# Filler matmuls on the tensor engine around the recurrence tail, decode selection and early attention pairs

A Trainium2 kernel in raw Bass, reviewed for correctness before it was run.

## The reference

~~~python
import math
import jax, jax.numpy as jnp
from jax import lax
import numpy as np
D_MODEL = 1024
BATCH = 1
SEQ = 1024
DEPTH = 1
DEC_BATCH = 8
DEC_SEQ = 1
PAST_LEN = 8192
PAGE_SIZE = 128
D_MIX = D_MODEL
N_HEADS_A = 8
HEAD_DIM_A = 64
N_KV_A = 2
N_HEADS_IDX = 8
HEAD_DIM_IDX = 64
TOPK_MAX = 256
Q_BLOCK = 128
N_HEADS_R = 8
DK_R = 64
DV_R = (D_MIX - N_HEADS_A * HEAD_DIM_A) // N_HEADS_R
HGRN_CHUNK = 64
D_FF = 2816
LN_EPS = 1e-5
RMS_EPS = 1e-6
DN_ALPHA = (2 * DEPTH) ** 0.25
DN_BETA = (8 * DEPTH) ** -0.25
A_Q = N_HEADS_A * HEAD_DIM_A
A_KV = N_KV_A * HEAD_DIM_A
I_Q = N_HEADS_IDX * HEAD_DIM_IDX
I_K = HEAD_DIM_IDX
I_W = N_HEADS_IDX
R_QF = N_HEADS_R * DK_R
R_V = N_HEADS_R * DV_R
SPLIT_SIZES = (A_Q, A_KV, A_KV, I_Q, I_K, I_W, R_QF, R_QF, R_V, R_V)
SPLIT_POINTS = tuple(int(s) for s in np.cumsum(SPLIT_SIZES)[:-1])
D_IN = int(sum(SPLIT_SIZES))
kernel_name = "hymba_dsa_hgrn2_macaron_deepnorm_step"
F32 = jnp.float32
def layer_norm(x, g, b):
    x32 = x.astype(F32)
    mu = jnp.mean(x32, -1, keepdims=True)
    xc = x32 - mu
    var = jnp.mean(xc * xc, -1, keepdims=True)
    return (xc * lax.rsqrt(var + LN_EPS) * g.astype(F32) + b.astype(F32)).astype(x.dtype)
def swiglu(x, wg, wu, wd):
    return (jax.nn.silu(x @ wg) * (x @ wu)) @ wd
def ffn_sublayer(x, wg, wu, wd, g, b):
    return layer_norm(DN_ALPHA * x + 0.5 * swiglu(x, wg, wu, wd), g, b)
def split_projection(h, w_in):
    return jnp.split(h @ w_in, SPLIT_POINTS, axis=-1)
def gather_rows(rows, idx):
    return jax.vmap(lambda a, i: a[i])(rows, idx)
def indexer_scores(qi, wi, kidx, valid):
    logits = jnp.einsum('bqhd,bld->bqhl', qi.astype(F32), kidx.astype(F32)) * (HEAD_DIM_IDX ** -0.5)
    score = jnp.einsum('bqh,bqhl->bql', wi.astype(F32) * (N_HEADS_IDX ** -0.5), jax.nn.relu(logits))
    return jnp.where(valid, score, -jnp.inf)
def sparse_attend(q, k_sel, v_sel, valid):
    B, Q, H, DH = q.shape
    G = k_sel.shape[3]
    qg = q.astype(F32).reshape(B, Q, G, H // G, DH)
    s = jnp.einsum('bqgrd,bqkgd->bqgrk', qg, k_sel.astype(F32)) * (DH ** -0.5)
    s = jnp.where(valid[:, :, None, None, :], s, -jnp.inf)
    p = jax.nn.softmax(s, axis=-1)
    o = jnp.einsum('bqgrk,bqkgd->bqgrd', p, v_sel.astype(F32))
    return o.reshape(B, Q, H * DH).astype(q.dtype)
def hgrn_lower_bound(lb_param, layer):
    return jnp.cumsum(jax.nn.softmax(lb_param.astype(F32), axis=0), axis=0)[layer]
def hgrn2_recurrence(q, k, v, logf, s0, chunk):
    B, T, H, DK = q.shape
    DV = v.shape[-1]
    n = T // chunk
    def to_chunks(a):
        return a.reshape(B, n, chunk, H, a.shape[-1]).transpose(1, 0, 3, 2, 4)
    tri = jnp.tril(jnp.ones((chunk, chunk), bool))[None, None, :, :, None]
    def step(S, inp):
        qc, kc, vc, gc = inp
        b = jnp.cumsum(gc, axis=2)
        diff = b[:, :, :, None, :] - b[:, :, None, :, :]
        decay = jnp.exp(jnp.where(tri, diff, -jnp.inf))
        A = jnp.einsum('bhtd,bhsd,bhtsd->bhts', qc, kc, decay)
        o = jnp.einsum('bhts,bhse->bhte', A, vc) + jnp.einsum('bhtd,bhde->bhte', qc * jnp.exp(b), S)
        b_last = b[:, :, -1:, :]
        S = jnp.exp(b_last[:, :, 0, :])[..., None] * S + jnp.einsum('bhsd,bhse->bhde', kc * jnp.exp(b_last - b), vc)
        return S, o
    S, o = lax.scan(step, s0, (to_chunks(q), to_chunks(k), to_chunks(v), to_chunks(logf)))
    o = o.transpose(1, 0, 3, 2, 4).reshape(B, T, H, DV)
    return o, S
def hgrn2_branch(rq, rf, ri, rg, lb, norm_g, s0, chunk):
    B, T, _ = rq.shape
    f = lb + (1.0 - lb) * jax.nn.sigmoid(rf.astype(F32))
    logf = jnp.log(f)
    kk = 1.0 - f
    shp = (B, T, N_HEADS_R, DK_R)
    o, s_new = hgrn2_recurrence(rq.astype(F32).reshape(shp), kk.reshape(shp),
                                ri.astype(F32).reshape(B, T, N_HEADS_R, DV_R),
                                logf.reshape(shp), s0.astype(F32), chunk)
    o = o * lax.rsqrt(jnp.mean(o * o, -1, keepdims=True) + RMS_EPS)
    o = o.reshape(B, T, R_V) * norm_g.astype(F32) * jax.nn.silu(rg.astype(F32))
    return o.astype(rq.dtype), s_new.astype(rq.dtype)
def mixer_prompt(h, w_in, w_out, lb, norm_g):
    B, S, _ = h.shape
    q, k, v, qi, ki, wi, rq, rf, ri, rg = split_projection(h, w_in)
    q = q.reshape(B, S, N_HEADS_A, HEAD_DIM_A)
    k = k.reshape(B, S, N_KV_A, HEAD_DIM_A)
    v = v.reshape(B, S, N_KV_A, HEAD_DIM_A)
    qi = qi.reshape(B, S, N_HEADS_IDX, HEAD_DIM_IDX)
    n_sel = min(TOPK_MAX, S // 4)
    qbs = min(Q_BLOCK, S)
    nb = S // qbs
    key_pos = jnp.arange(S)
    def blocks(a):
        return a.reshape((B, nb, qbs) + a.shape[2:]).swapaxes(0, 1)
    def attend_block(args):
        q_b, qi_b, w_b, start = args
        pos = start + jnp.arange(qbs)
        valid = key_pos[None, :] <= pos[:, None]
        score = indexer_scores(qi_b, w_b, ki, valid[None])
        _, idx = lax.top_k(score, n_sel)
        flat = idx.reshape(B, qbs * n_sel)
        k_sel = gather_rows(k, flat).reshape(B, qbs, n_sel, N_KV_A, HEAD_DIM_A)
        v_sel = gather_rows(v, flat).reshape(B, qbs, n_sel, N_KV_A, HEAD_DIM_A)
        return sparse_attend(q_b, k_sel, v_sel, idx <= pos[None, :, None])
    starts = jnp.arange(nb, dtype=jnp.int32) * qbs
    o_attn = lax.map(attend_block, (blocks(q), blocks(qi), blocks(wi), starts))
    o_attn = o_attn.swapaxes(0, 1).reshape(B, S, A_Q)
    s0 = jnp.zeros((B, N_HEADS_R, DK_R, DV_R), F32)
    o_r, s_new = hgrn2_branch(rq, rf, ri, rg, lb, norm_g, s0, min(HGRN_CHUNK, S))
    m = jnp.concatenate([o_attn, o_r], axis=-1) @ w_out
    return m, k, v, ki, s_new
def mixer_sample(h, cache_k, cache_v, cache_kidx, state, page_table, w_in, w_out, lb, norm_g):
    B, T, _ = h.shape
    q, k, v, qi, ki, wi, rq, rf, ri, rg = split_projection(h, w_in)
    q = q.reshape(B, T, N_HEADS_A, HEAD_DIM_A)
    k = k.reshape(B, T, N_KV_A, HEAD_DIM_A)
    v = v.reshape(B, T, N_KV_A, HEAD_DIM_A)
    qi = qi.reshape(B, T, N_HEADS_IDX, HEAD_DIM_IDX)
    n_pages = page_table.shape[1]
    past = n_pages * PAGE_SIZE
    L = past + T
    n_sel = min(TOPK_MAX, L // 4)
    ki_past = cache_kidx[page_table].reshape(B, past, HEAD_DIM_IDX).astype(ki.dtype)
    ki_all = jnp.concatenate([ki_past, ki], axis=1)
    pos = past + jnp.arange(T)
    valid = jnp.arange(L)[None, :] <= pos[:, None]
    score = indexer_scores(qi, wi, ki_all, valid[None])
    _, idx = lax.top_k(score, n_sel)
    in_past = (idx < past)[..., None, None]
    pidx = jnp.minimum(idx, past - 1)
    phys = page_table[jnp.arange(B)[:, None, None], pidx // PAGE_SIZE]
    off = pidx % PAGE_SIZE
    nidx = jnp.clip(idx - past, 0, T - 1).reshape(B, T * n_sel)
    k_new = gather_rows(k, nidx).reshape(B, T, n_sel, N_KV_A, HEAD_DIM_A)
    v_new = gather_rows(v, nidx).reshape(B, T, n_sel, N_KV_A, HEAD_DIM_A)
    k_sel = jnp.where(in_past, cache_k[phys, off].astype(k.dtype), k_new)
    v_sel = jnp.where(in_past, cache_v[phys, off].astype(v.dtype), v_new)
    o_attn = sparse_attend(q, k_sel, v_sel, idx <= pos[None, :, None])
    o_r, s_new = hgrn2_branch(rq, rf, ri, rg, lb, norm_g, state, T)
    m = jnp.concatenate([o_attn, o_r], axis=-1) @ w_out
    return m, k, v, ki, s_new
def setup_inputs(seed: int = 0) -> dict:
    key = jax.random.key(seed)
    ks = jax.random.split(key, 32)
    n_pages = PAST_LEN // PAGE_SIZE
    n_used = DEC_BATCH * n_pages
    n_phys = n_used + max(1, n_used // 4)
    def nrm(k, shape, scale=1.0):
        return jax.random.normal(k, shape, F32) * scale
    def gain(k, shape):
        return 1.0 + 0.02 * jax.random.normal(k, shape, F32)
    page_table = jax.random.permutation(ks[0], n_phys)[:n_used].reshape(DEC_BATCH, n_pages).astype(jnp.int32)
    return {
        "x_prompt": nrm(ks[1], (BATCH, SEQ, D_MODEL)),
        "x_sample": nrm(ks[2], (DEC_BATCH, DEC_SEQ, D_MODEL)),
        "cache_k": nrm(ks[3], (DEPTH, n_phys, PAGE_SIZE, N_KV_A, HEAD_DIM_A)),
        "cache_v": nrm(ks[4], (DEPTH, n_phys, PAGE_SIZE, N_KV_A, HEAD_DIM_A)),
        "cache_kidx": nrm(ks[5], (DEPTH, n_phys, PAGE_SIZE, HEAD_DIM_IDX)),
        "state_hgrn": nrm(ks[6], (DEPTH, DEC_BATCH, N_HEADS_R, DK_R, DV_R), 0.5),
        "page_table": page_table,
        "w_in": nrm(ks[7], (DEPTH, D_MODEL, D_IN), D_MODEL ** -0.5),
        "w_out": nrm(ks[8], (DEPTH, D_MIX, D_MODEL), DN_BETA * D_MIX ** -0.5),
        "hgrn_lb": nrm(ks[9], (DEPTH + 1, R_QF)),
        "hgrn_norm_g": gain(ks[10], (DEPTH, R_V)),
        "ffn1_wg": nrm(ks[11], (DEPTH, D_MODEL, D_FF), D_MODEL ** -0.5),
        "ffn1_wu": nrm(ks[12], (DEPTH, D_MODEL, D_FF), D_MODEL ** -0.5),
        "ffn1_wd": nrm(ks[13], (DEPTH, D_FF, D_MODEL), DN_BETA * D_FF ** -0.5),
        "ffn2_wg": nrm(ks[14], (DEPTH, D_MODEL, D_FF), D_MODEL ** -0.5),
        "ffn2_wu": nrm(ks[15], (DEPTH, D_MODEL, D_FF), D_MODEL ** -0.5),
        "ffn2_wd": nrm(ks[16], (DEPTH, D_FF, D_MODEL), DN_BETA * D_FF ** -0.5),
        "ln1_g": gain(ks[17], (DEPTH, D_MODEL)),
        "ln1_b": nrm(ks[18], (DEPTH, D_MODEL), 0.02),
        "ln2_g": gain(ks[19], (DEPTH, D_MODEL)),
        "ln2_b": nrm(ks[20], (DEPTH, D_MODEL), 0.02),
        "ln3_g": gain(ks[21], (DEPTH, D_MODEL)),
        "ln3_b": nrm(ks[22], (DEPTH, D_MODEL), 0.02),
    }
def reference(x_prompt, x_sample, cache_k, cache_v, cache_kidx, state_hgrn, page_table,
              w_in, w_out, hgrn_lb, hgrn_norm_g,
              ffn1_wg, ffn1_wu, ffn1_wd, ffn2_wg, ffn2_wu, ffn2_wd,
              ln1_g, ln1_b, ln2_g, ln2_b, ln3_g, ln3_b):
    yp, ys = x_prompt, x_sample
    kp_l, vp_l, kip_l, sp_l = [], [], [], []
    ks_l, vs_l, kis_l, ss_l = [], [], [], []
    for l in range(DEPTH):
        lb = hgrn_lower_bound(hgrn_lb, l)
        hp = ffn_sublayer(yp, ffn1_wg[l], ffn1_wu[l], ffn1_wd[l], ln1_g[l], ln1_b[l])
        hs = ffn_sublayer(ys, ffn1_wg[l], ffn1_wu[l], ffn1_wd[l], ln1_g[l], ln1_b[l])
        mp, kp, vp, kip, sp = mixer_prompt(hp, w_in[l], w_out[l], lb, hgrn_norm_g[l])
        ms, ksn, vsn, kisn, ssn = mixer_sample(hs, cache_k[l], cache_v[l], cache_kidx[l], state_hgrn[l],
                                            page_table, w_in[l], w_out[l], lb, hgrn_norm_g[l])
        hp = layer_norm(DN_ALPHA * hp + mp, ln2_g[l], ln2_b[l])
        hs = layer_norm(DN_ALPHA * hs + ms, ln2_g[l], ln2_b[l])
        yp = ffn_sublayer(hp, ffn2_wg[l], ffn2_wu[l], ffn2_wd[l], ln3_g[l], ln3_b[l])
        ys = ffn_sublayer(hs, ffn2_wg[l], ffn2_wu[l], ffn2_wd[l], ln3_g[l], ln3_b[l])
        kp_l.append(kp); vp_l.append(vp); kip_l.append(kip); sp_l.append(sp)
        ks_l.append(ksn); vs_l.append(vsn); kis_l.append(kisn); ss_l.append(ssn)
    k_prompt = jnp.stack(kp_l)
    v_prompt = jnp.stack(vp_l)
    kidx_prompt = jnp.stack(kip_l)
    state_prompt = jnp.stack(sp_l)
    k_sample = jnp.stack(ks_l)
    v_sample = jnp.stack(vs_l)
    kidx_sample = jnp.stack(kis_l)
    state_sample = jnp.stack(ss_l)
    return (yp, ys, k_prompt, v_prompt, kidx_prompt, state_prompt, k_sample, v_sample, kidx_sample, state_sample)
_drawn_inputs = setup_inputs
def setup_inputs(seed=0):
    import zlib
    import numpy as np
    out = dict(_drawn_inputs(seed))
    spreads = {}
    factors = {'hgrn_norm_g': 23.426,
     'ln2_g': 2.817,
     'ln2_b': 2.911,
     'ln3_g': 7.572,
     'ln3_b': 7.774,
     'cache_k': 3.427,
     'cache_v': 2.736,
     'cache_kidx': 2.822}
    for name, (base, spread) in spreads.items():
        noise = np.random.default_rng([zlib.crc32(name.encode()), seed]).standard_normal(out[name].shape)
        drawn = base * np.exp(spread * noise) if base else spread * noise
        out[name] = __import__('jax').numpy.asarray(drawn.astype(out[name].dtype))
    for name, factor in factors.items():
        out[name] = (out[name] * factor).astype(out[name].dtype)
    return out
~~~

## The kernel before

This version passed the check below.

Parts that the change does not touch are left out, as marked.

~~~python
import math
from contextlib import ExitStack
import numpy as np
import concourse.bass as bass
from concourse import mybir
def build_decoder_step(nc, I, O):
    f32, u32, i32 = mybir.dt.float32, mybir.dt.uint32, mybir.dt.int32
    ALU, ACT, AX = mybir.AluOpType, mybir.ActivationFunctionType, mybir.AxisListType
    P = 128
    D = 1024
    DT = D // P
    SEQ, NB = 1024, 8
    TOK = SEQ + NB
    TG = 3
    TW = TOK // TG
    BLK = SEQ // P
    FF = 2816
    FT = FF // P
    SLAB = 256
    NSLAB = FF // SLAB
    H, HD, GRP = 8, 64, 2
    TOPK = 256
    PAGE, NPAGES, NPHYS = 128, 64, 640
    FIRST_TOPK = TOPK // P
    QB0, KB0, QI0, KI0, RQ0, RF0, RI0, RG0 = 0, 512, 768, 1280, 1352, 1864, 2376, 2888
    ALPHA = 2.0 ** 0.25
    LN_EPS, RMS_EPS = 1e-5, 1e-6
    NEG = -3.0e38
    MASKED = 1.0e30
    KSCALE = HD ** -0.5
    ctx = ExitStack()
    with ctx:
        def sb(name, shape, dt=f32):
            return ctx.enter_context(nc.sbuf_tensor(name, shape, dt))
        def sem(name):
            return ctx.enter_context(nc.semaphore(name))
        def dram(name, shape):
            return nc.dram_tensor(name, shape, f32, kind="Internal").ap()
        ACTS = sb("acts", [P, DT, TOK])
        BIG = sb("big", [P, FT * TOK])
        WEIGHTS = sb("weight_ring", [P, 4 * DT * SLAB + 4 * TOK + P])
        RING = WEIGHTS[:, 0:4 * DT * SLAB].rearrange("p (s c) -> p s c", s=4)
        TMP = WEIGHTS[:, 4 * DT * SLAB:]
        WD = sb("down_weights", [P, 2, FT * P])
        AUX = sb("aux", [P, 2048 + 258 + 512])
        PS = ctx.enter_context(nc.psum_tensor("ps", [P, 8, 512], f32))
        IDENT = sb("ident", [P, P])
        MEAN1 = sb("mean_ones", [P, P])
        HALF1 = sb("half_ones", [P, P])
        TRI = sb("tri", [P, P])
        ROW63 = sb("row63", [P, P])
        CAUSAL = AUX[:, 2306:2306 + 2 * P]
        LEVELS = sb("level_masks", [P, 7, P], mybir.dt.uint8)
        PARAMS = sb("params", [P, 6, DT])
        LB = sb("lower_bound", [P, 4, 4])
        BITS = sb("bits", [P, 33], u32)
        IOTA = AUX[:, 2562:2562 + TOPK]
        SLOT = sb("slot", [P, 2])
        CAND = sb("candidate", [P, 10], u32)
        FOUND = sb("found", [P, 10], u32)
        REJ = sb("rejected", [P, 10], u32)
        CNT = sb("counts", [P, 10])
        SMALL = sb("small", [P, 240])
        PGI = sb("page_ids", [P, 4], i32)
        PGX = sb("page_rows", [P, 8, 4], u32)
        GIDX = sb("gather_rows", [P, 16], u32)
        FP = FT // 2
        KH = DT // 2
        TQ, TH = TOK // 4, TOK // 2
        NQ = 5
        R0, R1 = WEIGHTS[:, 0:4096], WEIGHTS[:, 8224:12320]
        WDF = WD[:, :, :].rearrange("p s c -> p (s c)")
        GATE = BIG[:, 8256:12384].rearrange("p (f t) -> p f t", t=TOK)
        UP = WDF[:, 0:4128].rearrange("p (f t) -> p f t", t=TOK)
        REM = [x[:, 2:4, :] for x in (GATE, UP)]
        REST = [x.rearrange("p (k c) -> p k c", c=2 * P) for x in (AUX[:, 0:2048], BIG[:, 17028:19076])]
        PART = AUX[:, 2048:2048 + TQ]
        S1W, S2W = AUX[:, 1024:2048], AUX[:, 0:1024]
        IN_W = 1 << 20
        X_SUM = {6: 0, 7: IN_W + 6160, 4: 12384, 5: 14964}
        X_PART = {(1, 0): IN_W + 4096, (1, 1): IN_W + 4612, (1, 2): IN_W + 5128, (1, 3): IN_W + 5644,
# ... lines 82 to 88 left out
        def x_outer(o):
            if o in X_SUM:
                return x_memory(X_SUM[o], KH * TH).rearrange("p (k t) -> p k t", t=TH)
            return {1: ACTS[:, 0:KH, 0:TH], 2: ACTS[:, KH:DT, 0:TH], 3: ACTS[:, KH:DT, TH:TOK]}[o]
        def x_quarter(o, b, c):
            return x_outer(o)[:, 2 * b:2 * b + 2, TQ * c:TQ * c + TQ]
# ... lines 95 to 118 left out
        DOWN_OUTER = (1, 2, 7, 6, 4, 5, 3)
        DOWN_SLOT = {1: 0, 2: 1, 7: 2, 6: 1, 4: 0, 5: 1, 3: 2}
        ROWS_SLOT = {1: 0, 2: 1, 7: 2, 6: 1, 4: 2, 5: 1, 3: 0}
        D_W = [x.rearrange("p (f c) -> p f c", c=4 * P) for x in (WEIGHTS[:, 0:5632], WEIGHTS[:, 5632:11264], WDF)]
        D_H = [BIG[:, at:at + FP * TH].rearrange("p (f t) -> p f t", t=TH) for at in (0, 8256, 13932)]
        D_WSUM = {1: BIG[:, 20898:22178], 2: AUX[:, 0:1280], 3: AUX[:, 1280:2560]}
        D_HSUM = {1: BIG[:, 5676:6966], 2: BIG[:, 6966:8256], 3: BIG[:, 19608:20898]}
        D_REST = AUX[:, 2560:2560 + 2 * P]
# ... lines 127 to 143 left out
        LN_AT = [(TQ * i, TQ) for i in range(4)] * 2 + [(0, 2 * P), (2 * P, 2 * P)]
        LN_SET = (0, 0, 0, 0, 1, 1, 1, 1, 2, 2)
# ... lines 146 to 154 left out
        XIN = [BIG[:, at:at + D] for at in (0, D, 2 * D, 3 * D, 4 * D, 5676, 6700, 13408, 12384)]
        SCRAP = BIG[:, 19056:19056 + 6 * P]
        C4 = 4 * TOK
        QIT = BIG[:, 0:C4].rearrange("p (f t) -> p f t", t=TOK)
        QT = BIG[:, C4:2 * C4].rearrange("p (f t) -> p f t", t=TOK)
        RI = BIG[:, 2 * C4:2 * C4 + 4096].rearrange("p (b c) -> p b c", c=512)
        OTA, OTR = QIT, QT
        RG = BIG[:, 3 * C4:3 * C4 + 9 * 512].rearrange("p (b c) -> p b c", c=512)
# ... lines 163 to 165 left out
        KV = BIG[:, o_kv:o_kv + 9 * 256].rearrange("p (b c) -> p b c", c=256)
        assert o_kv + 9 * 256 <= FT * TOK
        XOUT = RING[:, 0, :].rearrange("p (u d) -> p u d", d=D)
        RAW0 = 4 * P
        RAW_ROWS = (P, P, P, P, NB)
        RAW_OUT = [BIG[:, 8256 + D * r:8256 + D * r + D] for r in range(5)]
        ROW_JUNK = TMP[:, 1536:1536 + D]
        LNG, LNB = RING[:, 1, 0:D], RING[:, 1, D:2 * D]
# ... lines 174 to 210 left out
        MIX = [[(w_in, QI0, 256)], [(w_in, QI0 + 256, 256)], [(w_in, KB0, 256)], [(w_in, KI0, 72)],
# ... lines 212 to 216 left out
        WOUT_SLOT = (0, 1, 2, 3)
        X_GROUP = (0, 0, 1, 1, 1, 2, 2, 2, 2)
        Y_BANK = [y % 3 for y in range(24)] + [3, 4, 5, 0, 1, 2, 3, 4]
# ... lines 220 to 226 left out
        OUTER = (1, 2, 6, 7, 4, 5, 3)
        STEPS_UP = [(m, 0, o) for m in range(2) for o in OUTER[:2]] + [(m, NQ, i) for m in range(2) for i in range(2)]
        STEPS_UP += [(m, 0, o) for m in range(2) for o in OUTER[2:]]
        STEPS_UP += [(m, q, o) for q in range(1, NQ) for m in range(2) for o in OUTER]
        NP = len(STEPS_UP) // 2
        UP_PAIR = {x: divmod(i, 2) for i, x in enumerate(STEPS_UP)}
        INNER = (1, 2, 6, 7, 5, 3, 4)
# ... lines 234 to 248 left out
        SU_AT = [sum(4 if STEPS_UP[2 * i][1] == NQ else 8 for i in range(p)) for p in range(NP + 1)]
# ... lines 250 to 254 left out
        X_ORDER = [(o, i) for i in (0, 1, 2, 3) for o in (1, 2)] + [5, 6, 7, 4]
# ... lines 256 to 266 left out
        FINAL = {2: (0, 0), 4: (1, 0), 5: (1, 1), 3: (0, 1)}
        SILU_ORDER = [(q, o) for m, q, o in STEPS_UP if m == 0 and (o in FINAL if q < NQ else o == 1)]
        H_ORDER = [(q, o) for m, q, o in STEPS_UP if m == 1 and (o in FINAL if q < NQ else o == 1)]
# ... lines 270 to 275 left out
        EPS = SMALL[:, 232:236]
        MIXER = True
        KX = TMP[:, 0:4096].rearrange("p (u c) -> p u c", c=1024)
        KD = BIG[:, 2 * C4 + 2304:2 * C4 + 3072].rearrange("p (u c) -> p u c", c=384)
        KXT = BIG[:, 3 * C4 + 2560:3 * C4 + 4608].rearrange("p (u c) -> p u c", c=1024)
        KREL = BIG[:, 3 * C4 + 1024:3 * C4 + 1536].rearrange("p (u c) -> p u c", c=2 * P)
        RELU = BIG[:, 3 * C4:3 * C4 + 2048].rearrange("p (u c) -> p u c", c=1024)
        QITOK = BIG[0:NB, 3 * C4 + 2048:3 * C4 + 2560].rearrange("p (h d) -> p h d", d=HD)
        QIPROD = BIG[0:NB, 3 * C4 + 2560:3 * C4 + 3072].rearrange("p (h d) -> p h d", d=HD)
        SCORE_AT = {b: P * sum(range(FIRST_TOPK + 1, b + 1)) for b in range(FIRST_TOPK, BLK)}
# ... lines 286 to 288 left out
        RIS = WDF[0:NB, o_wd:o_wd + 512]
        SEQ16 = WDF[:, o_wd:o_wd + 513]
        SDEC = WDF[:, o_wd + 516:o_wd + 516 + 516].rearrange("p (g k) -> p g k", k=PAGE + 1)
        SDECF = WDF[:, o_wd + 516:o_wd + 516 + 516]
        HD3 = WDF[:, o_wd + 1032:o_wd + 1128].rearrange("p (w t b) -> p w t b", w=3, t=4)
        QB = WDF[:, o_wd + 1128:o_wd + 1256].rearrange("p (r h b) -> p r h b", r=2, h=H)
        ONES16 = WDF[:, o_wd + 1256:o_wd + 1384]
        assert o_wd + 1384 <= 2 * FT * P
        KIW = AUX[:, 0:9 * 72].rearrange("p (b c) -> p b c", c=72)
        WIS = AUX[:, 648:648 + 72].rearrange("p (b h) -> p b h", h=H)
        WSEL = AUX[:, 720:784].rearrange("p (g b x) -> p g b x", g=4, b=2)
        PICK, WROW = AUX[:, 784:800], AUX[:, 800:804]
        QG = AUX[:, 804:932].rearrange("p (g x) -> p g x", g=4)
        JUNK = BIG[:, o_kv + 2304:o_kv + 2560].bitcast(mybir.dt.uint8)
        PASSED = {7: BIG[:, 0:1024], 6: BIG[:, 3 * TOK:3 * TOK + 896], 5: BIG[:, 3 * C4:3 * C4 + 768]}
        SEL = WEIGHTS[:, 0:3 * DT * SLAB].rearrange("p (u c) -> p u c", u=3)
        DRANK = SEL[:, 0, 0:516].rearrange("p (g k) -> p g k", k=PAGE + 1)
        DGT, DEQ, DRK = (SEL[:, 1, 516 * i:516 * i + 516] for i in range(3))
        DJUNK = SEL[:, 1, 1548:1548 + P]
        RESET = SEL[:, 2, 0:516]
        DONE_HOT = SEL[:, 2, 516:1540].rearrange("p (g r) -> p g r", r=TOPK)
        MASK_A, MASK_B = (WEIGHTS[:, 2 * DT * SLAB + 1024 * i:2 * DT * SLAB + 1024 * (i + 1)] for i in range(2))
        HK, HQ, HF = (BIG[:, TOK * i:TOK * (i + 1)] for i in range(3))
        SF, PF = TMP[:, 2048:3072], TMP[:, 3072:4096]
        LV = TMP[:, 0:2048].rearrange("p (u t) -> p u t", t=SEQ)
        KTOK = BIG[:, 3 * TOK:3 * TOK + SEQ].rearrange("p (c x) -> p c x", x=P)
        AT = AUX[:, 0:2048].rearrange("p (u c t) -> p u c t", u=2, c=BLK)
        SC = K3[:, 2, 0:9 * HD].rearrange("p (c e) -> p c e", e=HD)
        OSQ = BIG[:, 3 * TOK:3 * TOK + SEQ]
        OTOK = AUX[:, 0:1024].rearrange("p (u c) -> p u c", c=512)
        KS = BIG[:, 2 * C4:2 * C4 + 2048].rearrange("p (j c) -> p j c", c=P)
        VS = BIG[:, 2 * C4 + 2048:2 * C4 + 4096].rearrange("p (j c) -> p j c", c=P)
        KTD = TMP[:, 0:2056].rearrange("p (b c) -> p b c", c=TOPK + 1)
        SDD = TMP[:, 2056:2570].rearrange("p (r c) -> p r c", c=TOPK + 1)
        PTD = AUX[:, 0:512].rearrange("p (r u q h) -> p r u q h", r=2, u=2, q=4)
        PTN = AUX[0:1, 512:768].rearrange("p (r q h) -> p r q h", r=2, q=4)
        QD = AUX[:, 1024:2048].rearrange("p (r q c) -> p r q c", r=2, q=4)
        OD = K3[0:H, 1, 0:1024].rearrange("p (b c) -> p b c", c=P)
        VN = K3[0:1, 2, 0:1024].rearrange("p (b c) -> p b c", c=P)
        S0, VB, T1, T2 = (RING[:, 3, 512 * i:512 * i + 512].rearrange("p (b e) -> p b e", b=NB) for i in range(4))
        OR2 = RIS[0:2, :]
        ODR, ODSQ = SDECF[0:NB, 0:512], WDF[0:NB, SCORE_AT[7]:SCORE_AT[7] + 512]
        OD8 = BIG[0:NB, o_k3:o_k3 + 512]
        NORMG = sb("norm_g", [P, 4])
        DCNT, GTC, PCC = SMALL[:, 32:33], SMALL[:, 36:40], SMALL[:, 40:48]
        NEED, EXCL, INCL = SMALL[:, 48:52], SMALL[:, 52:56], SMALL[:, 56:60]
        KEY, PG = SMALL[:, 64:80], SMALL[:, 80:96]
        NMX, MX = SMALL[:, 96:100], SMALL[:, 100:104]
        SUMS = SMALL[:, 104:120].rearrange("p (u h) -> p u h", h=H)
        RSUM = SMALL[:, 120:128]
        CHUNK_END = SMALL[:, 224:232]
        SS, SR = SMALL[:, 128:144], SMALL[:, 144:160]
        CGP, NEEDP = SMALL[:, 160:166], SMALL[:, 166:172]
        DL, SN = SMALL[0:NB, 172:180], SMALL[0:NB, 180:181]
        NF, DMX, DSUM = SMALL[:, 184:186], SMALL[:, 192:194], SMALL[:, 200:202]
        NOT_LAST, NOT_NEW = SMALL[:, 208:210], SMALL[:, 210:212]
        DSS = SMALL[0:NB, 216:224]
# ... lines 346 to 383 left out
        KVI = 256 + 72
        UNITS = [("f", "qi", 0 + j // 2, j % 2, 0, j) for j in range(4)]
# ... lines 386 to 391 left out
        KVI_READY = [UNITS.index(("t", "kvi", 2, KVI, b, 0)) + 1 for b in range(9)]
        def slab(m, width):
            return WEIGHTS[:, DT * SLAB * (m % 4):DT * SLAB * (m % 4) + DT * width].rearrange("p (k c) -> p k c", c=width)
        WOVEN = 4
# ... lines 396 to 400 left out
        SHORT_PAIRS = 8
        PAIRS = 3 * H
        STEPS_AFTER = [0] * (SHORT_PAIRS + 4) + [3, 3, 2] * 4
# ... lines 404 to 424 left out
        BESIDE, AFTER = [], []
# ... lines 426 to 441 left out
        RF_READY = [max(u for u, x in enumerate(UNITS) if x[1] == "rf" and x[5] == t) + 1 for t in range(4)]
        RQ_READY = [max(u for u, x in enumerate(UNITS) if x[1] == "rq" and x[5] == t) + 1 for t in range(4)]
        RG_READY = [max(u for u, x in enumerate(UNITS) if x[1] == "rg" and x[5] == j) + 1 for j in range(2)]
        RIS_READY = max(u for u, x in enumerate(UNITS) if x[1] == "ri" and x[4] == BLK) + 1
        RI_READY = max(u for u, x in enumerate(UNITS) if x[1] == "ri") + 1
        NBITS = 32
        ROUNDS = 32
        assert N2 - N1 - WOVEN == ROUNDS
        DEC_SLOTS = [(t, lv, e) for t in range(3) for lv in range(2, 8) for e in range(2) if lv < 7 or e == 0][:NBITS]
        ORDER = (4, 5, 6, 7, 3, 2, 1, 0)
        MASK_SLOTS = {(1, 3): (4, 0), (1, 4): (4, 1), (1, 5): (5, 0), (1, 6): (5, 1), (2, 5): (6, 0), (2, 6): (6, 1)}
        MASKED_AT = {b: n + 1 for n, b in enumerate(b for b in ORDER if b >= FIRST_TOPK)}
        def steps():
            return [(b, h) for b in ORDER for h in range(H)]
        STEPS = steps()
        SHORT = 4 * H
# ... lines 458 to 465 left out
        NPASS = 8
# ... lines 467 to 636 left out
        def pe_mixer(pe, cols, mean, var):
            T, M = nc.tensor.transpose, nc.tensor.matmul
            loaded = [0]
            def unit(u, first=0, end=DT):
# ... lines 641 to 652 left out
                for k in range(first, end):
                    if kind == "f":
                        w = RING[:, m % 4, :].rearrange("p (k c) -> p k c", c=SLAB)
                        last = M(PS[:, unit_bank(u), 0:TW], w[:, k, P * a:P * a + P], ACTS[:, k, cols(x)],
                                 start=k == 0, stop=k == DT - 1)
                    else:
                        rows = P if x < BLK else NB
                        w = slab(m, a)
                        last = M(PS[0:rows, unit_bank(u), 0:a], ACTS[:, k, P * x:P * x + rows], w[:, k, :],
                                 start=k == 0, stop=k == DT - 1)
                if end == DT:
                    last.then_inc(unit_done, 1)
            def turn_heads(b):
# ... lines 666 to 669 left out
                for i in range(3):
                    last = T(PS[:, head_bank(b), P * i:P * i + rows], KD[0:rows, b % 2, P * i:P * i + P], IDENT[0:rows, 0:rows])
                last.then_inc(k_turned, 1)
            for u in range(N0):
# ... lines 674 to 680 left out
            def turn_sample_queries():
                pe.wait_ge(unit_out, N1)
                pe.wait_ge(ix_relu, 2 * SHORT_PAIRS + 8)
                for j in range(4):
                    last = T(PS[0:NB, 6, P * j:P * j + P], QIT[:, j, SEQ:TOK], IDENT[:, :])
                last.then_inc(qid_turned, 1)
            for pr in range(PAIRS):
# ... lines 688 to 726 left out
            def turn_keys(r):
# ... lines 728 to 730 left out
                for j in range(8):
                    last = T(PS[:, 3 + j // 4, P * (j % 4):P * (j % 4) + P], KX[:, r % 4, P * j:P * j + P], IDENT[:, :])
                last.then_inc(kx_turned, 1)
            def key_logits(r):
                gp = r // 8
                pe.wait_ge(kxt_a, r + 1)
                if r >= 2:
                    pe.wait_ge(dix_read, r - 1)
                for c in range(4):
                    rows = slice(32 * c, 32 * c + 32)
                    last = M(PS[rows, 5 + r % 2, 0:2 * P].rearrange("p (u x) -> p u x", u=2),
                             QG[:, gp, :],
                             KXT[:, r % 2, :].rearrange("p (u c x) -> p u c x", u=2, c=4)[:, :, c, :], start=True, stop=True)
                last.then_inc(dix_done, 1)
            def key_scores(r):
                gp, sub = divmod(r, 8)
                pe.wait_ge(dix_read, r + 1)
                if gp and sub == 0:
                    pe.wait_ge(dix_red, 2 * gp)
                for j in range(2):
                    at = 16 * sub + 8 * j
                    last = M(PS[:, 7, 0:2 * P].rearrange("p (b c) -> p b c", b=2)[:, :, at:at + 8],
                             KREL[:, r % 2, P * j:P * j + P], WSEL[:, gp, :, :], start=True, stop=True)
                last.then_inc(dix_scored, 1)
            pe.wait_ge(consts, 4)
            for r in range(0, ROUNDS, 2):
                turn_keys(r)
                unit(N1 + WOVEN + r)
                turn_keys(r + 1)
                if r:
                    key_scores(r - 2)
                    key_scores(r - 1)
                unit(N1 + WOVEN + r + 1)
                key_logits(r)
                key_logits(r + 1)
            key_scores(ROUNDS - 2)
            key_scores(ROUNDS - 1)
            pe.wait_ge(kxt_a, ROUNDS)
            pe.wait_ge(dix_red, 8)
            def count(k):
                pe.wait_ge(dcmp_done, k + 1)
                M(PS[:, 3, 0:1], ONES16, DCNT, start=True, stop=True).then_inc(dcnt_done, 1)
            def select_a():
                pe.wait_ge(fin_a, 1)
                M(PS[:, 3, 0:4], HALF1[:, :], GTC, start=True, stop=True)
                M(PS[:, 3, 8:12], TRI[:, :], DRK.rearrange("p (g k) -> p g k", k=PAGE + 1)[:, :, PAGE], start=True, stop=True)\
                    .then_inc(fin_a_mm, 1)
            def select_b():
                pe.wait_ge(fin_b, 1)
                M(PS[:, 3, 16:20], TRI[:, :], DRK.rearrange("p (g k) -> p g k", k=PAGE + 1)[:, :, PAGE], start=True, stop=True)
                M(PS[:, 3, 24:28], ROW63[:, :], DGT.rearrange("p (g k) -> p g k", k=PAGE + 1)[:, :, PAGE], start=True, stop=True)\
                    .then_inc(fin_b_mm, 1)
            def select_c(gp):
                pe.wait_ge(fin_c, gp + 1)
                if gp >= 2:
                    pe.wait_ge(fin_c_read, gp - 1)
                for sh in range(2):
                    for half in range(2):
                        rows = slice(64 * half, 64 * half + 64)
                        last = M(PS[:, 2 * (gp % 2) + half, 129 * sh:129 * sh + 129],
                                 DONE_HOT[rows, gp, P * sh:P * sh + P], DRANK[rows, gp, :], start=True, stop=True)
                last.then_inc(fin_c_mm, 1)
            def level_products(t, lv):
                if lv == 0:
                    pe.wait_ge(h_gate, t + 1)
                    pe.wait_ge(unit_out, RQ_READY[t])
                    if t:
                        pe.wait_ge(h_state, BLK * t)
                else:
                    pe.wait_ge(h_lev, 7 * t + lv)
                x = (lv + t) % 2
                if lv:
                    if lv <= 6:
                        pe.wait_ge(h_at, 6 * t + max(lv, 2))
                    else:
                        pe.wait_ge(h_ax, 3 * t + lv - 6)
                    for c in range(BLK):
                        for hd in range(2):
                            rows = slice(64 * hd, 64 * hd + 64)
                            kq, h = LV[rows, x, P * c:P * c + P], 1 << (lv - 1)
                            m = P - h if lv >= 5 else P
                            keys = HK[rows, P * c:P * c + P] if lv == 1 else kq
                            last = M(PS[0:m, level_bank(lv) + hd, HD * c:HD * c + HD], keys[:, 0:m], halves(kq, h)[1],
                                     start=True, stop=True)
                    last.then_inc(h_mm, 1)
                    return
                for half in range(2):
                    if t and half:
                        pe.wait_ge(h_oc, t)
                    for c in range(4 * half, 4 * half + 4):
                        for hd in range(2):
                            rows = slice(64 * hd, 64 * hd + 64)
                            last = M(PS[:, 4 + 2 * half + hd, P * (c % 4):P * (c % 4) + P], HK[rows, P * c:P * c + P],
                                     HQ[rows, P * c:P * c + P], start=True, stop=True)
                    last.then_inc(h_mm, 1)
            for t in range(4):
                for lv in range(NPASS):
                    if (t, lv, 0) in DEC_SLOTS:
                        count(DEC_SLOTS.index((t, lv, 0)))
                    level_products(t, lv)
                    here = BESIDE[t][lv]
                    if len(here) > 1:
                        unit(here[0])
                    if (t, lv, 1) in DEC_SLOTS:
                        count(DEC_SLOTS.index((t, lv, 1)))
                    for u in here[1:] if len(here) > 1 else here:
                        unit(u)
                    if t == 3:
                        if lv == 3:
                            select_a()
                        elif lv == 4:
                            select_b()
                    if lv == 5:
                        for u in AFTER[t][0:1]:
                            unit(u)
                    elif lv == 6:
                        for u in AFTER[t][1:3]:
                            unit(u)
                pe.wait_ge(h_kt, t + 1)
                pe.wait_ge(h_ax, 3 * t + 2)
                for c in range(BLK):
                    last = T(PS[:, 4 + c // 4, P * (c % 4):P * (c % 4) + P], LV[:, t % 2, P * c:P * c + P], IDENT[:, :])
                last.then_inc(h_kt_mm, 1)
                pe.wait_ge(h_at, 6 * (t + 1))
                pe.wait_ge(h_ax, 3 * (t + 1))
                def out(hd, c):
                    return PS[:, 6 + hd, HD * c:HD * c + HD]
                for c in range(BLK):
                    for hd in range(2):
                        e0 = P * t + HD * hd
                        M(out(hd, c), AT[:, hd, c, :], RI[:, c, e0:e0 + HD], start=c == 0, stop=True, skip_group_check=True)
                pe.wait_ge(h_ktok, t + 1)
                for c in range(BLK):
                    for hd in range(2):
                        rows = slice(64 * hd, 64 * hd + 64)
                        last = M(PS[rows, 4, HD * c:HD * c + HD], KTOK[:, c, rows], RI[:, c, P * t + HD * hd:P * t + HD * hd + HD],
                                 start=True, stop=True)
                last.then_inc(h_u, 1)
                if t == 3:
                    select_c(0)
                    select_c(1)
                for c in range(1, BLK):
                    pe.wait_ge(h_state, BLK * t + c)
                    for hd in range(2):
                        rows = slice(64 * hd, 64 * hd + 64)
                        last = M(out(hd, c), LV[rows, (t + 1) % 2, P * c:P * c + P], SC[rows, c, :],
                                 start=False, stop=True, skip_group_check=True)
                last.then_inc(h_o, 1)
            select_c(2)
            select_c(3)
            pe.wait_ge(h_oc, 4)
            pe.wait_ge(h_state, 4 * BLK)
            def qk_pair(q):
                b, h = STEPS[2 * q]
                n = P * (b + 1)
                if q:
                    pe.wait_ge(at_sm, 2 * q if n > 512 or STEPS[2 * q - 1][0] > 3 else 2 * q - 2)
                for c in range(0, n, 512):
                    for e in range(2):
                        rows = slice(64 * e, 64 * e + 64)
                        k0 = 4 + 2 * e + (c // 512 if n > 512 else q % 2)
                        last = M(PS[:, k0, 0:min(512, n - c)], QT[rows, h // 2, P * b:P * b + P],
                                 K3[rows, h // 4, c:min(c + 512, n)], start=True, stop=True)
                        if c + 512 >= n:
                            last.then_inc(at_qk, 1)
            def turn_probs(i):
                b, _ = STEPS[i]
                pe.wait_ge(at_exp, i + 1)
                if i > SHORT + 1:
                    pe.wait_ge(at_ptc, i - 1)
                elif i:
                    pe.wait_ge(at_ptc, min(i, SHORT))
                for j in range(b + 1):
                    last = T(PS[:, j // 4 if i < SHORT else i % 2, P * (j % 4):P * (j % 4) + P],
                             probs(i)[:, P * j:P * j + P], IDENT[:, :])
                last.then_inc(at_tr, 1)
            def pv(i):
                b, h = STEPS[i]
                pe.wait_ge(at_ptc, i + 1)
                bi = i // H
                if h == 0 and bi >= 2:
                    pe.wait_ge(otr_copied, bi - 1)
                    pe.wait_ge(or2_ready, min(bi - 1, 4))
                for j in range(b + 1):
                    c = P + HD * (h // 4)
                    last = M(PS[:, 2 + bi % 2, HD * h:HD * h + HD], probs_turned(i)[:, P * j:P * j + P], KV[:, j, c:c + HD],
                             start=j == 0, stop=j == b)
                last.then_inc(at_pv, 1)
            def turn_out_rows(bi):
                pe.wait_ge(at_on, bi + 1)
                for j in range(4):
                    last = T(PS[:, 2 + bi % 2, P * j:P * j + P], OTOK[:, bi % 2, P * j:P * j + P], IDENT[:, :])
                last.then_inc(at_ott, 1)
            def turn_gated(bi):
# ... lines 925 to 929 left out
                for j in range(4):
                    last = T(PS[:, 2 + bi % 2 if bi < 7 else 2, P * j:P * j + P], RG[:, b, P * j:P * j + P], IDENT[:, :])
                last.then_inc(otr_mm, 1)
            def state_out(t):
# ... lines 934 to 965 left out
            for a in range(4):
                for j in range(4):
                    last = T(PS[:, 4 + a, P * j:P * j + P], KS[:, 4 * a + j, :], IDENT[:, :])
                last.then_inc(d_kt, 1)
            turn_out_rows(7)
# ... lines 971 to 978 left out
            def sample_turn():
                pe.wait_ge(d_p, 1)
                for r in range(2):
                    for half in range(2):
                        T(PS[:, 3, P * (2 * r + half):P * (2 * r + half) + P], SDD[:, r, P * half:P * half + P], IDENT[:, :])
                    last = T(PS[0:1, 4, P * r:P * r + P], SDD[:, r, TOPK:TOPK + 1], IDENT[:, :])
                last.then_inc(d_pt, 1)
            def sample_values():
# ... lines 987 to 995 left out
            def sample_rows():
                pe.wait_ge(od8_ready, 1)
                pe.wait_ge(oa_in, 16)
                for k in range(DT):
                    last = T(PS[:, 3, NB * k:NB * k + NB], (OD8 if k < 4 else ODR)[:, P * (k % 4):P * (k % 4) + P], IDENT[0:NB, 0:NB])
                last.then_inc(od8_mm, 1)
            pe.wait_ge(at_otc, BLK)
# ... lines 1003 to 1251 left out
        def dve_mixer(dve, V, link, step, centre, sqsum, scale):
# ... lines 1253 to 1321 left out
            link(V.tensor_reduce(PICK.rearrange("p (x b) -> p x b", b=2),
                                 IDENT.rearrange("p (x h b) -> p x b h", h=H, b=2), AX.X, ALU.add))
            for gp in range(4):
                link(V.tensor_scalar(WSEL[:, gp, :, :].rearrange("p b x -> p x b"), PICK.rearrange("p (x b) -> p x b", b=2),
# ... lines 1326 to 1425 left out
            def keep_top(b, part):
                j, n, s = b - FIRST_TOPK, P * (b + 1), score(b)
                T_ = cand[:, j:j + 1]
# ... lines 1429 to 1467 left out
            def mask(t, lv):
# ... lines 1469 to 1478 left out
                for half in range(2):
                    dve.wait_ge(h_mm, 9 * t + half + 1)
                    ps = PS[:, 4 + 2 * half:6 + 2 * half, :].rearrange("p u (c t) -> p u c t", t=P)
                    at = AT[:, :, 4 * half:4 * half + 4, :]
                    m = IDENT[:, :].unsqueeze(1).unsqueeze(1).to_broadcast([P, 2, 4, P])
                    V.tensor_tensor(at, ps, m, ALU.mult).then_inc(h_at, 1)
            def states(t):
# ... lines 1486 to 1620 left out
            for tg in range(4):
                for d in range(DT):
                    y = DT * tg + d
                    dve.wait_ge(y_done, y + 1)
                    a = ACTS[:, d, TQ * tg:TQ * tg + TQ]
                    V.scalar_tensor_tensor(a, a, ALPHA, PS[:, Y_BANK[y], 0:TQ], ALU.mult, ALU.add).then_inc(z_done, 1)
                    if y == 1:
# ... lines 1628 to 1827 left out
        def _(pe):
            T, M = nc.tensor.transpose, nc.tensor.matmul
            def turn_in(b):
                pe.wait_ge(x_loaded[X_GROUP[b]], 16 * X_GROUP.count(X_GROUP[b]))
                rows = P if b < BLK else NB
                for half in range(2):
# ... lines 1834 to 1837 left out
                    for k in range(4):
                        last = T(PS[:, bank, k * P:k * P + rows],
                                 XIN[b][0:rows, (4 * half + k) * P:(4 * half + k + 1) * P], IDENT[0:rows, 0:rows])
                    last.then_inc(x_turned, 1)
            def cols(tg):
# ... lines 1843 to 1993 left out
            def turn_out(b):
# ... lines 1995 to 1997 left out
                for half in range(2):
# ... lines 1999 to 2001 left out
                    for k in range(4):
                        last = T(PS[:, 6 + u % 2, k * P:k * P + P], ACTS[:, 4 * half + k, b * P:b * P + P], IDENT[:, :])
                    last.then_inc(y_turned, 1)
            def turn_raw(r):
# ... lines 2006 to 2011 left out
                for d in range(DT):
                    last = T(PS[0:RAW_ROWS[r], 2 * (r % 4) + d // 4, P * (d % 4):P * (d % 4) + P],
                             ACTS[:, d, at:at + RAW_ROWS[r]], IDENT[:, :])
                last.then_inc(y_turned, 1)
            def ffn(ff):
# ... lines 2017 to 2049 left out
        def _(act):
            A = nc.scalar.activation
# ... lines 2052 to 2056 left out
            act.wait_ge(consts, 1)
            A(SMALL[:, 236:237], IDENT[:, 0:1], ACT.Silu)
            def group(n):
                at, w = LN_AT[n]
                return ACTS[:, :, at:at + w]
            def square(n):
                act.wait_ge(ln_xc, n + 1)
# ... lines 2064 to 2078 left out
            def turned_in(b):
                rows = P if b < BLK else NB
                for half in range(2):
                    act.wait_ge(x_turned, 2 * b + half + 1)
                    A(ACTS[:, 4 * half:4 * half + 4, b * P:b * P + rows],
                      PS[:, 6 + half, :].rearrange("p (k t) -> p k t", t=P)[:, :, 0:rows], ACT.Copy).then_inc(x_ready, 1)
            def up_pair(ff, p):
# ... lines 2086 to 2165 left out
            for n in (4, 5, 6):
                square(n)
                sd(n)
                if n < 6:
                    gain(n)
            A(SMALL[:, 237:238], IDENT[:, 0:1], ACT.Silu)
            ffn(1)
            for r in range(5):
# ... lines 2174 to 2182 left out
        def _(dve):
            V = nc.vector
# ... lines 2185 to 2189 left out
            def turned_in(b):
                rows = P if b < BLK else NB
                for half in range(2):
                    u = 2 * b + half
                    bank = u % 8
                    dve.wait_ge(x_turned, u + 1)
                    V.tensor_copy(ACTS[:, 4 * half:4 * half + 4, b * P:b * P + rows],
                                  PS[:, bank, :].rearrange("p (k t) -> p k t", t=P)[:, :, 0:rows]).then_inc(x_ready, 1)
            def group(n):
                at, w = LN_AT[n]
                return ACTS[:, :, at:at + w]
            def centre(n):
                dve.wait_ge(ln_mean, n + 1)
# ... lines 2203 to 2230 left out
            def half_sums(ff, which):
                if ff:
                    dve.wait_ge(ln_done, 8)
                else:
                    dve.wait_ge(x_ready, 18)
                x11, x12 = (ACTS[:, 0:KH, TH * i:TH * i + TH] for i in range(2))
                x21, x22 = (ACTS[:, KH:DT, TH * i:TH * i + TH] for i in range(2))
                for o in which:
                    if o == 5:
# ... lines 2240 to 2448 left out
            def down_outer_add(ff, j, e, part):
# ... lines 2450 to 2452 left out
                for di, tj in {1: [((0,), (0, 1)), ((1,), (0, 1))], 2: [((0,), (0,))], 7: [((1,), (0, 1))], 6: [((0,), (1,)), ((1,), (0, 1))],
# ... lines 2454 to 2456 left out
                    if len(di) == 2:
                        x = ACTS[:, d:DT:KH, t0:t0 + TQ * n]
                    elif len(tj) == 2:
                        x = ACTS[:, d, :].rearrange("p (h t) -> p h t", h=2)[:, :, TQ * c0:TQ * (c0 + n)]
                    else:
                        x = ACTS[:, d, t0:t0 + TQ * n]
                    y = src.unsqueeze(1).to_broadcast([P, 2, TQ * n]) if len(di) + len(tj) == 3 else src
                    if o == 1:
# ... lines 2465 to 2576 left out
        def _(pool):
            G = nc.gpsimd
            step = [0]
            def link(ins):
                step[0] += 1
                ins.then_inc(pool_step, 1)
                pool.wait_ge(pool_step, step[0])
            link(G.memset(IDENT[:, :], 0.0))
            G.affine_select(out=IDENT[:, :], in_=IDENT[:, :], compare_op=ALU.not_equal, fill=1.0, base=0,
                            pattern=[[-1, P]], channel_multiplier=1).then_inc(consts, 1)
            G.memset(MEAN1[:, :], 1.0 / D)
# ... lines 2588 to 2655 left out
            def token_sums(n, tiles, first=True, done=True):
                at, w = LN_AT[n]
                SUM = ln_row(n, 0)
                for d in tiles:
                    a = ACTS[:, d, at:at + w]
                    if first and d == tiles[0]:
                        if n:
# ... lines 2663 to 2668 left out
            def mixer_sums(g):
                n = 4 + g
                at, w = LN_AT[n]
                SUM = ln_row(n, 0)
                for d in range(DT):
                    pool.wait_ge(z_done, mixer_z(g) + d + 1)
                    a = ACTS[:, d, at:at + w]
                    if d == 0:
                        pool.wait_ge(ln_mean, n)
# ... lines 2678 to 2714 left out
_INS = ["x_prompt", "x_sample", "cache_k", "cache_v", "cache_kidx", "state_hgrn", "page_table", "w_in", "w_out",
        "hgrn_lb", "hgrn_norm_g", "ffn1_wg", "ffn1_wu", "ffn1_wd", "ffn2_wg", "ffn2_wu", "ffn2_wd",
        "ln1_g", "ln1_b", "ln2_g", "ln2_b", "ln3_g", "ln3_b"]
_OUTS = [("y_prompt", (1, 1024, 1024)), ("y_sample", (8, 1, 1024)), ("k_prompt", (1, 1, 1024, 2, 64)),
# ... lines 2719 to 2721 left out
def kernel(**inputs):
# ... lines 2723 to 2726 left out
    for name in _INS:
        a = np.ascontiguousarray(inputs[name])
        arrays[name] = a
        ins[name] = nc.dram_tensor(name, a.shape, mybir.dt.from_np(a.dtype), kind="ExternalInput").ap()
    for name, shape in _OUTS:
        outs[name] = nc.dram_tensor("out_" + name, shape, mybir.dt.float32, kind="ExternalOutput").ap()
# ... lines 2733 to 2736 left out
~~~

## The change

The tensor engine idles while it waits for other engines in the last recurrence head pair, in the decode top-k selection and in the first prompt attention steps, and idle windows drop its clock to half rate. The change adds `keep_active(n)`, which issues `n` 128×128 matmuls of `IDENT` against a block of `ACTS` into 128 columns of PSUM bank 1 whose result nobody reads. It is called at points where the engine would otherwise stall, with counts chosen to fill the gaps. No semaphore, operand or result of the real computation is meant to change.

~~~diff
--- before.py
+++ after.py
@@ -766,8 +766,11 @@
             key_scores(ROUNDS - 2)
             key_scores(ROUNDS - 1)
             pe.wait_ge(kxt_a, ROUNDS)
             pe.wait_ge(dix_red, 8)
+            def keep_active(n):
+                for _ in range(n):
+                    M(PS[:, 1, 3 * P:4 * P], IDENT[:, :], ACTS[:, 0, 0:P], start=True, stop=True)
             def count(k):
                 pe.wait_ge(dcmp_done, k + 1)
                 M(PS[:, 3, 0:1], ONES16, DCNT, start=True, stop=True).then_inc(dcnt_done, 1)
             def select_a():
@@ -835,8 +838,9 @@
                         count(DEC_SLOTS.index((t, lv, 1)))
                     for u in here[1:] if len(here) > 1 else here:
                         unit(u)
                     if t == 3:
+                        keep_active(2)
                         if lv == 3:
                             select_a()
                         elif lv == 4:
                             select_b()
@@ -866,24 +870,30 @@
                         last = M(PS[rows, 4, HD * c:HD * c + HD], KTOK[:, c, rows], RI[:, c, P * t + HD * hd:P * t + HD * hd + HD],
                                  start=True, stop=True)
                 last.then_inc(h_u, 1)
                 if t == 3:
+                    keep_active(4)
                     select_c(0)
+                    keep_active(2)
                     select_c(1)
                 for c in range(1, BLK):
                     pe.wait_ge(h_state, BLK * t + c)
                     for hd in range(2):
                         rows = slice(64 * hd, 64 * hd + 64)
                         last = M(out(hd, c), LV[rows, (t + 1) % 2, P * c:P * c + P], SC[rows, c, :],
                                  start=False, stop=True, skip_group_check=True)
                 last.then_inc(h_o, 1)
+            keep_active(4)
             select_c(2)
+            keep_active(4)
             select_c(3)
             pe.wait_ge(h_oc, 4)
             pe.wait_ge(h_state, 4 * BLK)
             def qk_pair(q):
                 b, h = STEPS[2 * q]
                 n = P * (b + 1)
+                if q < 3 * H // 2:
+                    keep_active(3)
                 if q:
                     pe.wait_ge(at_sm, 2 * q if n > 512 or STEPS[2 * q - 1][0] > 3 else 2 * q - 2)
                 for c in range(0, n, 512):
                     for e in range(2):
~~~

## The check

The check is the build for the chip, then a run in the instruction-level simulator with its race detector on. The run must end, and the outputs must be finite and agree with the reference within bounds. The ways it can end:

A. it passes
B. a data race: two accesses to the same memory (SBUF, PSUM or DRAM) that nothing orders, a PSUM bank conflict among them
C. a semaphore race: a wait that different increments can meet, or an increment or clear that is not ordered with a wait and can change what the wait sees
D. deadlock or hang: instructions wait on each other for ever, whether the build finds the cycle, the simulator stops, or the run times out
E. NaN or inf turns up in an output or on the way
F. wrong values: finite, but they differ from the reference by more than the check allows
G. a read of memory that was never written or still holds another tile's data, or an access out of bounds
H. the build refuses the kernel: no space, an operand or instruction that the hardware rules do not allow, or a check of the builder such as low-precision accumulation
I. the chip stops the program with an error

## The review, before the run

**Semaphores and deadlock.** `keep_active` contains neither `wait_ge` nor `then_inc`, so every count stays as it was. No wait can become unsatisfiable, and no semaphore gains an increment.

**Operands.** `IDENT` is written once, under `consts`. `ACTS[:, 0, 0:P]` already holds the normalised activations that the projection units read. In the code shown, its next writer is the residual add. That add waits on `y_done`, which later matmuls on the same in-order engine raise, so the read is ordered. Both operands are finite.

**Shape and legality.** The output is 128 fp32 columns in one bank, and both operands start at partition 0. `start=True, stop=True` opens and closes a group at once.

**Written bits.** `start=True` clears the bits of the whole of bank 1. The shown calls fall between complete units or transposes. The group that stays open across calls, `out(hd, c)`, lives in banks 6/7; each `pv` group closes within its own call and lives in banks 2/3. No partial sum in bank 1 is lost.

**Byte overlap in bank 1, columns 384:512.**
- `select_c` writes two blocks of 129 columns, so 0:258.
- "f" units write 0:TW, which is 0:344. The kvi unit is 328 wide.
- For `i < SHORT`, `turn_probs` puts block j at bank `j // 4`, columns `P * (j % 4)`. In those steps only j = 7 reaches 384:512 of bank 1, and that needs b = 7.
- `q < 3 * H // 2` means q 0..11, which is steps 0..23 and b = 4, 5, 6. At most columns 0:384 of bank 1 are used there.

The bytes are disjoint, so the real values survive if only bytes count.

**Bank ownership.** The Trainium skill's PSUM page says that two engines may not touch the same bank and quadrant at once, even at disjoint columns, and that semaphores must guard by bank. The dummy covers all 128 partitions, hence all four quadrants of bank 1. So every access to bank 1 by VectorE or ScalarE must be ordered against it.

- `select_c(0)` writes banks `2 * (gp % 2) + half`, so banks 0 and 1, and raises `fin_c_mm`. Its reader starts on that increment. The next PE instructions are now `keep_active(2)` into bank 1, with no wait. PE writes while another engine reads bank 1.
- The old code protects this bank: `if gp >= 2: pe.wait_ge(fin_c_read, gp - 1)` stands before `select_c(2)` reuses banks 0 and 1. The new `keep_active(4)` sits before `select_c(2)` and therefore ahead of that wait.
- `keep_active(4)` after `select_c(2)` repeats the first case. Bank 1 has just been handed to its reader.
- In `qk_pair`, `keep_active(3)` comes before the `at_sm` wait. The old body of `qk_pair` touches banks 4–7 only, so its waits never had to cover bank 1. `turn_probs` fills bank 1 for b = 4..6 and hands it to a copy that signals `at_ptc`; the dummy does not wait for `at_ptc`. Whether an earlier `pv` wait covers some trips depends on call order that is left out.
- In the t == 3 level loop, a unit whose `unit_bank` is 1 would be evacuated while `keep_active(2)` writes. `unit_bank` is not shown, so this one is uncertain.

Elsewhere the visible code follows bank-level discipline: level products wait on `h_at`/`h_ax`, score pairs on `at_sm`, and `key_scores` on `dix_red`. The new matmuls are the only unguarded PSUM writes found.

**Least trusted place:** the `keep_active(2)` between `select_c(0)` and `select_c(1)`, then the `keep_active(4)` on either side of `select_c(2)`. The main doubt is whether the detector judges PSUM by bank or by byte. By byte alone the change would pass.

A 0.20, B 0.74, C 0.01, D 0.01, E 0.01, F 0.01, G 0.01, H 0.005, I 0.005

Forecast: B

## The result

The version failed with a data race.

~~~text
PsumBankConflict: PSUM bank conflict (core 0): Activation READ(ps) and the earlier PE WRITE(ps) both use PSUM bank 1, partitions 0-31, and nothing orders them: the earlier instruction is PE instruction #3621 and engine Activation is only synchronized with PE instructions through #3619. Two engines may not access one 2048-byte PSUM bank within the same 32-partition quadrant at the same time, reads included and whether or not their bytes overlap (here partitions 0-127 on PE and 0-127 on Activation): the bank is one single-ported RAM per partition and the hardware does not arbitrate. On trn2 the NEFF runs to completion and NRT reports TRAINIUM_NC_ERROR_TYPE_PSUM_COLLISION (NRT_EXEC_COMPLETED_WITH_ERR, code 1004), a colliding read can return corrupted data and a colliding Activation or DVE write is mostly dropped; measured for every pairing of a PE write, an Activation read or write and a DVE read or write in one block, clean across quadrants and across banks. Order the two with a semaphore wait, or put them on different banks. (neuron-cc's scheduler fences such pairs, in a pass concourse does not run; Tile serializes the accesses to each PSUM bank.)
Prior Instruction I-6065 :  PE Matmult out=[dt.float32@ps_set+896:[[4096, 128], [1, 128]]] in=[dt.float32@acts_set:[[8256, 128], [1, 128]], dt.float32@ident_set:[[128, 128], [1, 128]]] start_tensor_calc=True stop_tensor_calc=True tile_size=(128, 128) tile_position=(0, 0) 
Current Instruction I-12466 : ACT Activation wait:S[unit_done]>=89 out=[dt.float32@big_set+14688:[[22704, 128], [1, 256]]] in=[dt.float32@ps_set+512:[[4096, 128], [1, 256]], 0, 1, 0] func=ActivationFunctionType.Silu  update:S[unit_out]++1
~~~

## The repair

A later version passed the same check. Against the failing version:

~~~diff
--- before.py
+++ after.py
@@ -761,21 +761,21 @@
                     key_scores(r - 2)
                     key_scores(r - 1)
                 unit(N1 + WOVEN + r + 1)
                 key_logits(r)
                 key_logits(r + 1)
             key_scores(ROUNDS - 2)
             key_scores(ROUNDS - 1)
             pe.wait_ge(kxt_a, ROUNDS)
             pe.wait_ge(dix_red, 8)
-            def keep_active(n):
+            def keep_active(n, bank, at=0):
                 for _ in range(n):
-                    M(PS[:, 1, 3 * P:4 * P], IDENT[:, :], ACTS[:, 0, 0:P], start=True, stop=True)
+                    M(PS[:, bank, at:at + HD], IDENT[:, :], ACTS[:, 0, 0:HD], start=True, stop=True)
             def count(k):
                 pe.wait_ge(dcmp_done, k + 1)
                 M(PS[:, 3, 0:1], ONES16, DCNT, start=True, stop=True).then_inc(dcnt_done, 1)
             def select_a():
                 pe.wait_ge(fin_a, 1)
                 M(PS[:, 3, 0:4], HALF1[:, :], GTC, start=True, stop=True)
                 M(PS[:, 3, 8:12], TRI[:, :], DRK.rearrange("p (g k) -> p g k", k=PAGE + 1)[:, :, PAGE], start=True, stop=True)\
                     .then_inc(fin_a_mm, 1)
             def select_b():
@@ -833,19 +833,18 @@
                     level_products(t, lv)
                     here = BESIDE[t][lv]
                     if len(here) > 1:
                         unit(here[0])
                     if (t, lv, 1) in DEC_SLOTS:
                         count(DEC_SLOTS.index((t, lv, 1)))
                     for u in here[1:] if len(here) > 1 else here:
                         unit(u)
                     if t == 3:
-                        keep_active(2)
                         if lv == 3:
                             select_a()
                         elif lv == 4:
                             select_b()
                     if lv == 5:
                         for u in AFTER[t][0:1]:
                             unit(u)
                     elif lv == 6:
                         for u in AFTER[t][1:3]:
@@ -865,40 +864,41 @@
                         M(out(hd, c), AT[:, hd, c, :], RI[:, c, e0:e0 + HD], start=c == 0, stop=True, skip_group_check=True)
                 pe.wait_ge(h_ktok, t + 1)
                 for c in range(BLK):
                     for hd in range(2):
                         rows = slice(64 * hd, 64 * hd + 64)
                         last = M(PS[rows, 4, HD * c:HD * c + HD], KTOK[:, c, rows], RI[:, c, P * t + HD * hd:P * t + HD * hd + HD],
                                  start=True, stop=True)
                 last.then_inc(h_u, 1)
                 if t == 3:
-                    keep_active(4)
+                    pe.wait_ge(unit_out, len(UNITS))
+                    keep_active(4, 2)
                     select_c(0)
-                    keep_active(2)
+                    keep_active(3, 2)
                     select_c(1)
                 for c in range(1, BLK):
                     pe.wait_ge(h_state, BLK * t + c)
                     for hd in range(2):
                         rows = slice(64 * hd, 64 * hd + 64)
                         last = M(out(hd, c), LV[rows, (t + 1) % 2, P * c:P * c + P], SC[rows, c, :],
                                  start=False, stop=True, skip_group_check=True)
                 last.then_inc(h_o, 1)
-            keep_active(4)
+            keep_active(4, 5)
             select_c(2)
-            keep_active(4)
+            keep_active(4, 5)
             select_c(3)
             pe.wait_ge(h_oc, 4)
             pe.wait_ge(h_state, 4 * BLK)
             def qk_pair(q):
                 b, h = STEPS[2 * q]
                 n = P * (b + 1)
-                if q < 3 * H // 2:
-                    keep_active(3)
+                if 2 <= q <= 12:
+                    keep_active(3, 2 + (2 * q - 3) // H % 2, HD * (H - 1))
                 if q:
                     pe.wait_ge(at_sm, 2 * q if n > 512 or STEPS[2 * q - 1][0] > 3 else 2 * q - 2)
                 for c in range(0, n, 512):
                     for e in range(2):
                         rows = slice(64 * e, 64 * e + 64)
                         k0 = 4 + 2 * e + (c // 512 if n > 512 else q % 2)
                         last = M(PS[:, k0, 0:min(512, n - c)], QT[rows, h // 2, P * b:P * b + P],
                                  K3[rows, h // 4, c:min(c + 512, n)], start=True, stop=True)
                         if c + 512 >= n:
~~~

## Which parts matter

Each of these was run through the same check:

- only the part of the repair at lines 842 to 842 (from `keep_active(2)`) of the failing version: failed with a data race ("PsumBankConflict: PSUM bank conflict (core 0): DVE READ(ps) and the earlier PE WRITE(ps) both use PSUM bank 1, partitions 0-31, and nothing orders them: the earlier instruction is PE instruction #3801 and engine DVE is only synchronized with PE instructions through #3779. Two engines may not access one 2048-byte PSUM bank within the same 32-partition quadrant at the same time, reads included and whether or not their bytes overlap (here partitions 0-127 on PE and 0-127 on DVE): the bank is one single-ported RAM per partition and the hardware does not arbi")

## Why

**The fault.** `keep_active` writes `PS[:, 1, 3 * P:4 * P]`, which is all 128 partitions of PSUM bank 1, with no `wait_ge` of its own. Its columns 384:512 are spare, but the bank is not. Other PE work hands bank 1 to other engines, and the filler may follow the hand-over directly.

**The reported pair.** The earlier instruction writes `ps_set+896`, which is 512 + 384: bank 1, column 384, 128 columns, from `acts_set` and `ident_set`. That is a `keep_active` matmul.

The later one is a Silu that reads 256 columns at `ps_set+512` (bank 1, columns 0:256) after `unit_done>=89`. Its output is at 14688 in `big`. RG starts at 3 * 4128 = 12384, and 14688 - 12384 = 2304 = 4 * 512 + 256. So it evacuates an "rg" unit: row block 4, second half.

Activation is synchronized with PE through #3619 and the conflict is with #3621. The call fits exactly. A unit ends with `last.then_inc(unit_done, 1)`, and in the level loop the next PE instructions for `t == 3` are `keep_active(2)`. If #3619 is the unit's last matmul, #3620 and #3621 are the two fillers. The wait on `unit_done` orders Activation after the unit but not after them. PE in turn does not wait for that unit's `unit_out` before it issues the fillers.

**What the partial run shows.** Deleting only line 842, the `keep_active(2)` in that loop, removes this message. The run then fails on another bank 1 pair: a DVE READ against PE write #3801, with DVE synchronized through #3779. So the level-loop call is the first failure, not the only one.

One count fits the second pair, if every matmul is one instruction and waits are not numbered. Let #3779 be the last matmul of `select_c(0)`. Then come 2 fillers, 4 matmuls of `select_c(1)`, 14 of the `out(hd, c)` loop, and #3801 is the second of the `keep_active(4)` before `select_c(2)`. That call stands ahead of the `fin_c_read` wait inside `select_c(2)`, which is the line that protects banks 0 and 1. The reader's code is left out, so this count is an inference.

**The repair.**
- The level-loop call is deleted, which removes the reported pair.
- Around `select_c(0)` the filler moves to bank 2. `select_c(0)` writes banks 0 and 1, so the filler no longer enters a bank just handed over. The new `pe.wait_ge(unit_out, len(UNITS))` first makes sure every projection unit has been evacuated.
- Around `select_c(2)` it moves to bank 5, away from banks 0–3 that `select_c` uses. The earlier `h_ktok` wait appears to cover the reader of bank 5's transposes; the code that raises it is left out.
- In `qk_pair` it moves to `2 + (2 * q - 3) // H % 2`, columns 448:512. That is the bank `pv(2 * q - 3)` writes, in the slot of the last head. The width of `HD` makes it fit that slot, and `q >= 2` keeps `2 * q - 3` from going negative. This relies on the bank still belonging to PE at that moment; the calling order is left out, but the repaired version passed.

As far as the printed code shows, these edits give the filler banks that PE owns at that moment, so they remove the race itself and do not merely silence the check. Going from 2 to 3 fillers after `select_c(0)` has nothing to do with it.

**Not settled.** No run tests any of the other call sites alone, so it is not shown that each of them raced. Nor is it shown whether the added `unit_out` wait is needed once the bank is 2. Dropping every `keep_active` call would give back the version that passed before.

## On a chip

Yes, it can do harm if the two accesses overlap in time, which is possible here because the filler follows the hand-over at once. By the Trainium skill's PSUM page, a TensorE write and a ScalarE or VectorE read of one bank and quadrant collide even at disjoint columns: the run ends with status 1004 and the read mostly returns wrong data. No chip run of this kernel is shown.

## The review in hindsight

The review chose the right letter and the right mechanism. The deciding step was to refuse the byte argument: it worked out that columns 384:512 are disjoint from the real data, then asked who owns bank 1 and found no wait in `keep_active`.

Its ranking differed from what ran. It put `keep_active(2)` after `select_c(0)` and the calls around `select_c(2)` first. It listed the level loop last, as "uncertain" because `unit_bank` is left out. The first failure was in that level loop. The doubt was fair, since the bank of a unit cannot be read from the printed code.

One hint was visible: `count`, `select_a` and `select_b` use bank 3, and the level-0 products use banks 4–7. That leaves few banks for the units that run beside them, so bank 1 was a likely one. The partial run then failed on a DVE read of bank 1, which agrees with the review's claim that more than one call races. The review's main doubt, bank or byte, is answered by the tool message: "whether or not their bytes overlap".

## What to carry to other kernels

When a change adds throwaway matmuls, give their output the same ownership check as a real result: by PSUM bank and 32-partition quadrant, not by free columns alone. Where PE itself still has results in that bank, check as well that the columns are free and that no open accumulation group loses its written bits to `start=True`. A filler issued right after the instruction whose increment releases a reader is not covered by that increment, so it needs a bank that PE still owns or a wait for the reader. Check every call site separately, because removing one racing call here only uncovered the next.
